# A change to a kernel

A Trainium2 kernel in raw Bass. Each change is traced through the code before it is run; then its result is given, and at the end why.

## The inputs

From the reference program:

~~~python
D_MODEL = 1024
BATCH = 1
SEQ = 512
DEPTH = 1
N_META = 16
BLOCK = 128
PAD = BLOCK - N_META
WINDOW = 128
A_HEADS = 8
A_KV_HEADS = 2
A_HEAD_DIM = 64
B_HEADS = 8
B_HEAD_DIM = 64
B_Q_RANK = 256
B_KV_RANK = 128
IDX_HEADS = 4
IDX_DIM = 64
TOPK_MAX = 256
N_BUCKETS = 32
MAX_DISTANCE = 128
TOTAL_HEADS = A_HEADS + B_HEADS
D_FF = -(-8 * D_MODEL // (3 * 256)) * 256
EPS = 1e-6
NEG = -1e30
IN_WIDTHS = (A_HEADS * A_HEAD_DIM, A_KV_HEADS * A_HEAD_DIM, A_KV_HEADS * A_HEAD_DIM,
             B_Q_RANK, B_KV_RANK, IDX_HEADS * IDX_DIM, IDX_DIM, IDX_HEADS, 2 * D_MODEL)
IN_SPLITS = tuple(sum(IN_WIDTHS[:i + 1]) for i in range(len(IN_WIDTHS) - 1))
D_IN = sum(IN_WIDTHS)
HEAD_DIM = 64
A_HEADS_2 = D_MODEL // 256
A_V_DIM = 2 * HEAD_DIM
A_WIDTH = A_HEADS_2 * A_V_DIM
B_HEADS_2 = D_MODEL // 128
B_KV_HEADS = max(1, B_HEADS_2 // 4)
B_GROUP = B_HEADS_2 // B_KV_HEADS
B_WIDTH = B_HEADS_2 * HEAD_DIM
D_FF_2 = -(-8 * D_MODEL // (3 * 256)) * 256
VA_W = A_WIDTH
def setup_inputs(seed=0):
    out = dict(first_inputs(seed))
    for name, value in second_inputs(seed + 1).items():
        if name != "x":
            out[name + "_2"] = value
    return out
def setup_inputs(seed=0):
    import zlib
    import numpy as np
    out = dict(_drawn_inputs(seed))
    spreads = {}
    factors = {'b_gates': 8.0,
     'q_norm_g': 8.0,
     'kv_norm_g': 4.826,
     'idx_k_ln_g': 3.27,
     'idx_k_ln_b': 5.704,
     'sinks': 8.0,
     'norm_mix_2': 3.536,
     'lambda_q1_2': 8.0,
     'lambda_k1_2': 3.091,
     'subln_gain_2': 6.679,
     'sink_logits_2': 64.0,
     'norm_ffn_2': 4.061,
     'norm_final_2': 8.052,
     'lambda_q2_2': 8.0,
     'lambda_k2_2': 8.0}
    for name, (base, spread) in spreads.items():
        noise = np.random.default_rng([zlib.crc32(name.encode()), seed]).standard_normal(out[name].shape)
        drawn = base * np.exp(spread * noise) if base else spread * noise
        out[name] = jnp.asarray(drawn.astype(out[name].dtype))
    for name, factor in factors.items():
        out[name] = (out[name] * factor).astype(out[name].dtype)
    return out
~~~

## The kernel

This version passes the check below. Parts that the changes do not touch are left out, as marked.

~~~python
from contextlib import ExitStack
import numpy as np
import concourse.bass as bass
from concourse import mybir
F32 = mybir.dt.float32
F32R = mybir.dt.float32r
BF16 = mybir.dt.bfloat16
I32 = mybir.dt.int32
ACT = mybir.ActivationFunctionType
ALU = mybir.AluOpType
AX_X = mybir.AxisListType.X
P = 128
D = 1024
KD = D // P
SEQ = 512
NB = SEQ // P
META = 16
NKEY = META + SEQ
MC = NB
FF = 2816
NFH = FF // P // 2
HD = 64
NH = 8
# ... lines 24 to 27 left out
BUCKETS = 32
QSCALE = HD ** -0.5
LAMBDA0 = 0.8 - 0.6
RSQRT_SEED = float(0x5F3759DF)
NEAR = 2 * P
LEN_A = NEAR + P - 1
LEN_B = NKEY + P - 1
# ... lines 35 to 59 left out
KC = {n: kc for n, _, kc, _ in PHASES}
# ... lines 61 to 70 left out
ROWS = [("attn_norm_g", KD), ("ffn_norm_g", KD), ("final_norm_g", KD), ("norm_mix_2", KD), ("norm_ffn_2", KD),
        ("norm_final_2", KD), ("b_gates", 2 * KD), ("q_norm_g", 2), ("subln_gain_2", 1)]
ROW = {}
NROWS = 0
for _n, _s in ROWS:
    ROW[_n] = NROWS
# ... lines 77 to 79 left out
class Tally:
    def __init__(self, eng, sem):
        self.eng, self.sem, self.n, self.off = eng, sem, 0, 0
    def link(self, ins):
        ins.then_inc(self.sem, 1)
        self.n += 1
        self.eng.wait_ge(self.sem, self.off + self.n)
# ... lines 87 to 113 left out
def build(nc, t, out):
    with ExitStack() as ctx:
        def sem(name):
            return ctx.enter_context(nc.semaphore(name))
# ... lines 118 to 120 left out
        def at(name, shape, offset, dt=F32):
            n = int(np.prod(shape[1:])) * size[dt]
            assert offset + n <= nc.sbuf_usable_end, (name, offset + n - nc.sbuf_usable_end)
            return nc.alloc_sbuf_tensor_at(name, shape, dt, offset=offset), -(-(offset + n) // 32) * 32
        def keep(name, shape, dt=F32):
            tensor, top[0] = at(name, shape, top[0], dt)
            return tensor
        hT = keep("hT", [P, KD, SEQ])
        stage = keep("stage", [P, 2, NFH * P])
# ... lines 130 to 133 left out
        ident = keep("ident", [P, P])
        identb = keep("identb", [P, P], BF16)
        ones = keep("ones", [P, P])
        gvec = keep("gvec", [P, NROWS])
        bhalf = keep("bhalf", [P, 2 * KD])
# ... lines 139 to 141 left out
        tab = keep("tab", [BUCKETS + 1, 2 * NH])
        wuv = keep("wuv", [P, NH * HD])
        wukT = keep("wukT", [P, 4, P])
        metaT = keep("metaT", [P, 2, KD, META])
# ... lines 146 to 149 left out
        st = keep("st", [P, 12, NH])
# ... lines 151 to 153 left out
        lam = keep("lam", [P, 4])
        neglam = keep("neglam", [P, 1])
        gate0 = top[0]
        gate = keep("gate", [P, 2 * KD, SEQ])
        xin, o = at("xin", [P, NB, D], gate0)
        metain, o = at("metain", [META, 2, D], o)
        junk, o = at("junk", [P, D], o)
        wuk, o = at("wuk", [P, NH * HD], o)
        rows, o = at("rows", [NROWS, P], o)
        lam4, o = at("lam4", [P, 4, HD], o)
        lamj, o = at("lamj", [P, HD], o)
        assert o <= top[0]
        hn0 = top[0]
        hn = keep("hn", [P, 2, KD, SEQ], F32R)
        oA, o = at("oA", [P, 2, 4, SEQ], hn0, F32R)
        oB, _ = at("oB", [P, 2, 4, SEQ], o, F32R)
        W3, o = at("W3", [P, 3, NKEY], o)
        PT, o = at("PT", [P, 2, (NB + 1) * P], o)
        lat, o = at("lat", [P, 2, P], o)
        assert o <= top[0]
        W6, o = at("W6", [P, 3, 2, NKEY], gate0)
# ... lines 175 to 180 stand in the diff
        biasB, o = at("biasB", [P, NH, NKEY], o)
        akT, o = at("akT", [P, NKEY], o)
        avn, o = at("avn", [P, NB + 1, P], o)
        cT, o = at("cT", [P, NKEY], o)
        cn, o = at("cn", [P, NB + 1, P], o)
        o1 = o
        bqT, o = at("bqT", [P, 2, SEQ], o)
        bqg, o = at("bqg", [P, 2, 2, SEQ], o, F32R)
        acc, o = at("acc", [P, NB, NKEY], o1)
# ... lines 190 to 199 left out
        on, o4 = at("on", [P, NB, SEQ], o2)
# ... lines 201 to 206 left out
        selm, _ = at("selm", [P, NB, NKEY], o, BF16)
        diag, o6 = at("diag", [P, NB, P], o)
        sq, o6 = at("sq", [P, SEQ], o6)
        sqacc, _ = at("sqacc", [P, 2, SEQ], tail)
        hotA, o5 = at("hotA", [BUCKETS + 1, LEN_A], tail)
        hotB, o5 = at("hotB", [BUCKETS + 1, LEN_B], o5)
        fA, o5 = at("fA", [NH, LEN_A], o5)
        assert o5 <= o
        fB, _ = at("fB", [NH, LEN_B], o1)
# ... lines 216 to 218 left out
        yw, _ = at("yw", [P, NB, SEQ], o)
# ... lines 220 to 229 left out
        yn, _ = at("yn", [P, NB, SEQ], tail)
        W3b, o = at("W3b", [P, 3, META + WIN2], ar0)
        PTb, o = at("PTb", [P, 2, WIN2 + P], o)
        mix, o = at("mix", [P, 2, KD, SEQ], ar0, F32R)
        mix32, _ = at("mix32", [P, 3, SEQ], o)
        hid, o = at("hid", [P, 2, NFH, SEQ], ar0, F32R)
        ft, o = at("ft", [P, 5, SEQ], o)
        assert o <= tail
        hgf, _ = at("hgf", [P, KD, SEQ], hn0)
        yout, _ = at("yout", [P, 2, D], gate0)
        psL = ctx.enter_context(nc.psum_tensor("psL", [P, 2, 512], F32))
        psS = ctx.enter_context(nc.psum_tensor("psS", [P, 4, 512], F32))
        def o_bank(i):
            return psS[:, 1, :] if i == 1 else psL[:, 1, :]
        psT = ctx.enter_context(nc.psum_tensor("psT", [P, 2, 512], F32))
        fA_dram = nc.dram_tensor("bias_by_distance_A", [NH, P, LEN_A + 1], F32).ap()
        fB_dram = nc.dram_tensor("bias_by_distance_B", [NH, P, LEN_B + 1], F32).ap()
        w_in = [sem(f"w_in{b}") for b in range(2)]
        hi = [sem(f"hi{b}") for b in range(2)]
# ... lines 249 to 258 stand in the diff
        diag_ok, bcast, R_ok, ssq_in, ssq_mm = [
            sem(n) for n in "diag_ok bcast R_ok ssq_in ssq_mm".split()]
        nat_t, nat_taken, nat_ok, key_t, key_taken, bqhi, bqlo = [
            sem(n) for n in "nat_t nat_taken nat_ok key_t key_taken bqhi bqlo".split()]
        lg_mm, lg_taken, lg_used = [sem(n) for n in "lg_mm lg_taken lg_used".split()]
        sel_ok, qabs_mm, qabs_ok = [sem(n) for n in "sel_ok qabs_mm qabs_ok".split()]
        th_ok = [sem(f"th_ok{b}") for b in range(2)]
        ph = {}
        for n in ("w1", "la", "df", "w2"):
            ph[n] = {k: sem(f"{n}_{k}") for k in "s neg p pt ptx pv lat o es on".split()}
        oT_mm, oT_taken, o_hi, o_lo = [sem(n) for n in "oT_mm oT_taken o_hi o_lo".split()]
        mix_ok, mix_hi, mix_lo, t_ok, hid_ok, hid_hi, hid_lo = [
            sem(n) for n in "mix_ok mix_hi mix_lo t_ok hid_ok hid_hi hid_lo".split()]
        h_sq, h_sq2, x2_sq, h_gain, hg_hi, hg_lo = [sem(n) for n in "h_sq h_sq2 x2_sq h_gain hg_hi hg_lo".split()]
        biasD_ok, biasW_ok, dist_ok, df_sum, y_sq, lam_e = [
            sem(n) for n in "biasD_ok biasW_ok dist_ok df_sum y_sq lam_e".split()]
        fin_gain, fin_t, fin_ok, fin_out = sem("fin_gain"), sem("fin_t"), sem("fin_ok"), [sem("fin_out0"), sem("fin_out1")]
        block = ctx.enter_context(nc.Block())
        def by_rows(w, k0=0, kc=None):
            v = w.rearrange("(k p) n -> p k n", p=P)
            return v if kc is None else v[:, k0:k0 + kc, :]
        win1, win2 = by_rows(t["w_in"][0]), by_rows(t["w_in_2"][0])
        @block.sync
        def _(sp):
            def load(name, i, b, src, col, piece=0, width=P):
                kc = KC[name]
                slot = stage[:, b, 0:kc * P].rearrange("p (k n) -> p k n", k=kc)
                if piece == 0 and not (name == "kv1" and isinstance(i, int) and i == 0):
                    sp.wait_ge(lo[b], PAIR0[name] + i)
# ... lines 288 to 297 stand in the diff
                load("iq1", 0, n, win1, 1152 + n * P)
            for n in range(4):
                for half in range(2):
                    load("aq1", n // 2, n % 2, win1, (n + 4 * half) * HD, half * HD, HD)
            for n in range(4):
                load("uq1", n // 2, n % 2, by_rows(t["w_uq"][0]), n * P)
            def layer_rest(l, win, gates_at, wa, wb, wo, wg, wu, wd):
                with sp.Fori(0, PAIRS[f"gates{l}"]) as i:
                    for b in range(2):
                        load(f"gates{l}", i, b, win, i * (2 * P) + (gates_at + b * P))
                with sp.Fori(0, PAIRS[f"br{l}"]) as i:
                    load(f"br{l}", i, 0, by_rows(wa), i * P)
                    load(f"br{l}", i, 1, by_rows(wb), i * P)
                with sp.Fori(0, PAIRS[f"out{l}"]) as i:
                    for b in range(2):
                        load(f"out{l}", i, b, by_rows(wo), i * (2 * P) + b * P)
                for half, ab in enumerate("ab"):
# ... lines 315 to 335 left out
            for n in range(NB):
                sp.wait_ge(fin_ok, 2 * n + 2)
                sp.dma_start(out[0, n * P:(n + 1) * P, :], yout[:, n % 2, :]).then_inc(fin_out[n % 2], 16)
            sp.wait_ge(fin_out[0], 32)
            sp.wait_ge(fin_out[1], 32)
        @block.gpsimd
        def _(pool):
# ... lines 343 to 349 left out
            for l, name in enumerate(("sinks", "sink_logits_2")):
                src = t[name]
                pool.dma_start(sinkb[:, l, :], bass.AP(tensor=src.tensor, offset=0, ap=[[0, P], [1, NH]])).then_inc(vec_in, 16)
            pool.dma_start(kvg[:], bass.AP(tensor=t["kv_norm_g"].tensor, offset=0, ap=[[0, P], [1, P]])).then_inc(vec_in, 16)
            for n, name in enumerate(("idx_k_ln_g", "idx_k_ln_b")):
                pool.dma_start(ikg[:, n, :], bass.AP(tensor=t[name].tensor, offset=0, ap=[[0, P], [1, HD]])).then_inc(vec_in, 16)
            for n, name in enumerate(("lambda_q1_2", "lambda_k1_2", "lambda_q2_2", "lambda_k2_2")):
                pool.dma_start(lam4[:, n, :], bass.AP(tensor=t[name].tensor, offset=0, ap=[[0, P], [1, HD]])).then_inc(lam_in, 16)
# ... lines 358 to 362 left out
            pool.wait_ge(fA_ok, 2)
# ... lines 364 to 369 left out
            def low(name, i, b):
                pool.wait_ge(hi[b], PAIR0[name] + i + 1)
                n = KC[name] * P
                pool.tensor_tensor(wl[:, b, 0:n], stage[:, b, 0:n], wh[:, b, 0:n].bitcast(F32), ALU.subtract).then_inc(lo[b], 1)
# ... lines 374 to 391 left out
                    pool.wait_ge(nat_t, 3)
                    pool.wait_ge(dist_ok, 3)
                    pool.memset(biasW[:, :, 0:META], 0.0)
                    pool.memset(biasW[:, :, META + WIN2:], 0.0)
                    for h in range(NH):
                        pool.tensor_scalar(biasW[:, h, META:META + WIN2], tmp[:, 0, 0:WIN2],
                                           -(2.0 ** -(h + 1.0)), None, ALU.mult).then_inc(biasW_ok, 1)
            lows("gates2")
            lows("br2")
# ... lines 401 to 416 stand in the diff
                    act.wait_ge(mm[b], PAIR0[name] + i)
                n = KC[name] * P
                act.activation(wh[:, b, 0:n], stage[:, b, 0:n], ACT.Copy).then_inc(hi[b], 1)
            def high_next(name, i, last):
                if not last:
                    high(name, i + 1, 0)
                elif AFTER[name]:
                    high(AFTER[name], 0, 0)
            def only_high(name):
                if PAIRS[name] == 2:
                    high(name, 0, 1)
                    high_next(name, 0, False)
                elif PAIRS[name] > 2:
                    with act.Fori(0, PAIRS[name] - 1) as i:
                        high(name, i, 1)
# ... lines 432 to 456 stand in the diff
            for k in range(2):
                g = ROW["q_norm_g"] + k
                act.activation(bqg[:, 0, k, :], bqT[:, k, :], ACT.Copy, scale=gvec[:, g:g + 1]).then_inc(bqhi, 1)
            only_high("uq1")
            for u in range(4 * NB):
                K = META + P * (u // 4 + 1)
                act.wait_ge(lg_mm, u + 1)
                if u >= 2:
                    act.wait_ge(lg_used, u - 1)
                src = psS[:, 2 * (u % 2):2 * (u % 2) + 2, :]
                if K > 512:
                    act.activation(relu[:, u % 2, :].rearrange("p (a b) -> p a b", a=2), src[:, :, 0:K // 2], ACT.Relu).then_inc(lg_taken, 1)
                else:
                    act.activation(relu[:, u % 2, 0:K], src[:, 0, 0:K], ACT.Relu).then_inc(lg_taken, 1)
            def gate_part(l, j):
                name, s = f"gates{l}", (j - 3) // 2
                if j >= 3 and j % 2 and s < 2 * KD:
# ... lines 474 to 476 left out
                    act.activation(gate[:, s, :], tmp[:, b, :], ACT.Tanh, bias=bias, scale=0.5).then_inc(th_ok[b], 1)
# ... lines 478 to 483 left out
            def softmax_unit(p, u, tile, col):
                act.wait_ge(p["neg"], u + 1)
                act.activation(tile, tile, ACT.Exp, bias=negm[:, col:col + 1],
                               accum_out=rsum[:, col:col + 1]).then_inc(p["p"], 1)
            def sink_part(p, l, i):
                act.wait_ge(p["es"], 2 * i + 1)
                act.activation(st[:, 3, :], st[:, 2, :], ACT.Exp).then_inc(p["es"], 1)
            def take_pt(p, u, chunks, dst):
# ... lines 492 to 497 left out
                act.activation(dst[:, 0:len(whole) * P], psT[:, 0, 0:len(whole) * P], ACT.Copy).then_inc(p["ptx"], 1)
            def heads_high(m, dst):
                for i in range(NB):
                    act.wait_ge(oT_taken, NB * m + i + 1)
                    act.activation(dst[:, 0, :, i * P:(i + 1) * P],
                                   tmp[:, i % 2, :].rearrange("p (c q) -> p c q", c=4), ACT.Copy).then_inc(o_hi, 1)
# ... lines 504 to 522 left out
            def branches(l):
                name, m0 = f"br{l}", (l - 1) * KD
                def pair(i, last):
# ... lines 526 to 529 left out
                    act.activation(mix[:, 0, bass.ds(i, 1), :], mix32[:, 2, :], ACT.Copy).then_inc(mix_hi, 1)
# ... lines 531 to 534 left out
            def squares_and_gain(name, norm, grow):
                def chunk(i, b):
                    act.wait_ge(ev[b], PAIR0[name] + i + 1)
                    act.wait_ge(h_sq2, 2 * i + (squares_cleared(norm) + b))
                    act.activation(sq[:], hT[:, bass.ds(2 * i + b, 1), :], ACT.Square).then_inc(h_sq, 1)
                    act.activation(hn[:, 0, bass.ds(2 * i + b, 1), :], hT[:, bass.ds(2 * i + b, 1), :], ACT.Copy,
                                   scale=gvec[:, bass.ds(2 * i + (grow + b), 1)]).then_inc(hg_hi, 1)
# ... lines 542 to 549 left out
            def swiglu(name, f0, early=0):
                def pair(i, last, early=False):
# ... lines 552 to 555 left out
                    act.activation(ft[:, 1, :], ft[:, 0, :], ACT.Tanh, scale=0.5).then_inc(t_ok, 1)
# ... lines 557 to 559 left out
                    act.activation(hid[:, 0, bass.ds(i, 1), :], ft[:, 4, :], ACT.Copy).then_inc(hid_hi, 1)
# ... lines 561 to 571 left out
            def chunk1(i, b):
                act.wait_ge(ev[b], PAIR0[name] + i + 1)
                act.wait_ge(h_sq2, 2 * i + (squares_cleared(1) + b))
                act.activation(sq[:], hT[:, bass.ds(2 * i + b, 1), :], ACT.Square).then_inc(h_sq, 1)
                act.wait_ge(h_gain, 2 * i + b + 1)
                act.activation(hn[:, 0, bass.ds(2 * i + b, 1), :], hT[:, bass.ds(2 * i + b, 1), :], ACT.Copy,
                               scale=gvec[:, bass.ds(2 * i + (ROW["norm_mix_2"] + b), 1)]).then_inc(hg_hi, 1)
# ... lines 579 to 596 left out
            for i in range(NB):
                act.wait_ge(y_sq, 2 * i)
                act.activation(sq[:], yn[:, i, :], ACT.Square).then_inc(y_sq, 1)
# ... lines 600 to 617 left out
            def chunk2(i, b):
                act.wait_ge(ev[b], PAIR0[name] + i + 1)
                act.wait_ge(h_sq2, 2 * i + (squares_cleared(3) + b))
                act.activation(sq[:], hT[:, bass.ds(2 * i + b, 1), :], ACT.Square).then_inc(h_sq, 1)
                act.activation(hgf[:, bass.ds(2 * i + b, 1), :], hT[:, bass.ds(2 * i + b, 1), :], ACT.Copy,
                               scale=gvec[:, bass.ds(2 * i + (ROW["norm_final_2"] + b), 1)]).then_inc(fin_gain, 1)
# ... lines 624 to 632 left out
        def _(v):
# ... lines 634 to 636 left out
            def low(name, i, b):
                if name in POOL_LOW:
                    return
                v.wait_ge(hi[b], PAIR0[name] + i + 1)
                n = KC[name] * P
                v.tensor_tensor(wl[:, b, 0:n], stage[:, b, 0:n], wh[:, b, 0:n].bitcast(F32), ALU.subtract).then_inc(lo[b], 1)
            def low_next(name, i, last):
                if not last:
                    low(name, i + 1, 0)
                elif AFTER[name]:
                    low(AFTER[name], 0, 0)
# ... lines 648 to 654 left out
            def rsqrt(x, y, n, parts=P):
                step, bits = rst[0:parts, 0:n], rsti[0:parts, 0:n]
                dv.link(v.tensor_scalar(bits, x.bitcast(I32), 1, None, ALU.logical_shift_right))
                dv.link(v.tensor_scalar(y.bitcast(I32), bits, -1.0, RSQRT_SEED, ALU.mult, ALU.add))
                for _ in range(3):
                    dv.link(v.scalar_tensor_tensor(out=step, in0=y, scalar=-0.5, in1=y, op0=ALU.mult, op1=ALU.mult))
                    dv.link(v.tensor_tensor(step, step, x, ALU.mult))
                    dv.link(v.scalar_tensor_tensor(out=y, in0=step, scalar=1.5, in1=y, op0=ALU.add, op1=ALU.mult))
            def diagonals(dst, r):
# ... lines 664 to 716 stand in the diff
                v.tensor_copy(dst[:, 0:META], psS[:, b, 0:META]).then_inc(ev[b], 1)
            def take_scaled(name, i, b, dst, by, scale=1.0):
                done(name, i, b)
# ... lines 720 to 729 stand in the diff
            low_next("bq1", 0, True)
            take_scaled("bq1", 0, 1, bqT[:, 1, :], R[:])
            v.wait_ge(ev[0], PAIR0["bq1"] + 1)
            v.wait_ge(ev[1], PAIR0["bq1"] + 1)
            dv.link(v.tensor_tensor(sq[:], bqT[:, 0, :], bqT[:, 0, :], ALU.mult))
            dv.link(v.tensor_tensor(tmp[:, 0, :], bqT[:, 1, :], bqT[:, 1, :], ALU.mult))
            v.tensor_tensor(sq[:], sq[:], tmp[:, 0, :], ALU.add).then_inc(ssq_in, 1)
            v.wait_ge(zeros, 1)
            v.wait_ge(nat_t, 1)
            for n, dst in enumerate((cn, ikn, avn)):
                dv.link(v.tensor_copy(dst[:, 0:NB, :], psS[:, n, :].rearrange("p (c f) -> p c f", c=NB)))
                ins = v.tensor_copy(dst[0:META, MC, :], psT[0:META, 0, n * P:(n + 1) * P])
            ins.then_inc(nat_taken, 1)
            v.wait_ge(nat_taken, 1)
            low("iq1", 0, 1)
# ... lines 745 to 757 left out
            v.wait_ge(vec_in, 80)
# ... lines 759 to 784 left out
            for k in range(2):
                g = ROW["q_norm_g"] + k
                v.scalar_tensor_tensor(out=bqg[:, 1, k, :], in0=bqT[:, k, :], scalar=gvec[:, g:g + 1], in1=bqg[:, 0, k, :].bitcast(F32),
                                       op0=ALU.mult, op1=ALU.subtract).then_inc(bqlo, 1)
# ... lines 789 to 794 left out
            v.tensor_copy(wukT[:], psS[:, 2, :].rearrange("p (c f) -> p c f", c=4)).then_inc(key_taken, 1)
            v.wait_ge(bcast, 2)
            v.tensor_copy(sq[:], psT[:, 1, :]).then_inc(R_ok, 1)
# ... lines 798 to 804 left out
            for u in range(4 * NB):
                i, h = divmod(u, 4)
                K = META + P * (i + 1)
# ... lines 808 to 810 left out
                v.scalar_tensor_tensor(out=acc[:, i, 0:K], in0=relu[:, u % 2, 0:K], scalar=iwn[:, i, h:h + 1],
                                       in1=acc[:, i, 0:K] if h else causal[:, NKEY - K:NKEY], op0=ALU.mult, op1=ALU.add).then_inc(lg_used, 1)
            v.wait_ge(lg_used, 4 * NB)
            def gate_part(l, j):
                if j >= 2 and j % 2 == 0 and (j - 2) // 2 < 2 * KD:
# ... lines 816 to 819 left out
                    v.tensor_tensor(tmp[:, b, :], psL[:, b, :], R[:], ALU.mult).then_inc(ev[b], 1)
            best = st[:, 9, :]
            ROUNDS = TOPK // 8
            def top_rounds(j):
                blk, n = divmod(j, ROUNDS // 2)
                K = META + P * (blk + 1)
# ... lines 826 to 830 left out
            def biased(p, u, tile, scores, bias, least, col):
                dv.link(v.tensor_tensor_reduce(out=tile, in0=scores, in1=bias, scale=1.0, scalar=least,
                                               op0=ALU.add, op1=ALU.max, accum_out=mx[:, col:col + 1]))
                v.tensor_scalar(negm[:, col:col + 1], mx[:, col:col + 1], -1.0, None, ALU.mult).then_inc(p["neg"], 1)
            def sink_sum(p, l, i):
                v.wait_ge(p["neg"], NH * (i + 1))
                v.tensor_tensor(st[:, 2, :], sinkb[:, l, :], negm[:, i * NH:(i + 1) * NH], ALU.add).then_inc(p["es"], 1)
            def sink_normed(p, i, dst):
# ... lines 839 to 842 left out
                v.tensor_tensor(dst[:, i, :].rearrange("p (h d) -> p h d", h=NH), psS[:, 2 * (i % 2) + 1, :].rearrange("p (h d) -> p h d", h=NH),
                                spread(st[:, 5, :], HD), ALU.mult).then_inc(p["on"], 1)
            def heads_low(m, dst, gain=None):
                for i in range(NB + 1):
                    if i < NB:
# ... lines 848 to 850 left out
                        if gain is None:
                            v.tensor_copy(tmp[:, i % 2, :], psS[:, i, :]).then_inc(oT_taken, 1)
                        else:
                            v.tensor_scalar(tmp[:, i % 2, :], psS[:, i, :], gain, 1.0 - LAMBDA0, ALU.mult, ALU.mult).then_inc(oT_taken, 1)
                    if i:
                        v.wait_ge(o_hi, NB * m + i)
                        c = slice((i - 1) * P, i * P)
                        v.tensor_tensor(dst[:, 1, :, c], tmp[:, (i - 1) % 2, :].rearrange("p (c q) -> p c q", c=4),
                                        dst[:, 0, :, c].bitcast(F32), ALU.subtract).then_inc(o_lo, 1)
# ... lines 860 to 862 left out
            for j in range(len(units) + 4):
                if j < len(units):
                    i, h, _, W, _ = units[j]
# ... lines 866 to 878 left out
            for h in range(NH):
                v.wait_ge(qabs_mm, h + 1)
                v.tensor_scalar(qabs[:, h, :], psL[:, h % 2, :], QSCALE, None, ALU.mult).then_inc(qabs_ok, 1)
            units = list(latent_units())
            p = ph["la"]
            for j in range(len(units) + 6):
                if j < len(units):
                    i, h, K, _ = units[j]
# ... lines 887 to 891 left out
                if j >= 5 and (j - 5) % NH == NH - 1:
# ... lines 893 to 896 left out
                    v.tensor_tensor(on[:, i, :].rearrange("p (h d) -> p h d", h=NH), o_bank(i).rearrange("p (h d) -> p h d", h=NH),
                                    spread(st[:, 5, :], HD), ALU.mult).then_inc(p["on"], 1)
                if 3 <= j < len(units) + 3:
# ... lines 900 to 903 left out
                    v.tensor_copy(lat[:, u % 2, :], psL[:, 0, 0:P]).then_inc(p["lat"], 1)
            heads_low(1, oB)
            def branches(l):
                name, m0 = f"br{l}", (l - 1) * KD
                def pair(i, last):
                    low(name, i, 1)
                    done(name, i, 0)
                    v.scalar_tensor_tensor(out=mix32[:, 0, :], in0=gate[:, bass.ds(i, 1), :], scalar=1.0, in1=psL[:, 0, :],
                                           op0=ALU.add, op1=ALU.mult).then_inc(ev[0], 1)
                    low_next(name, i, last)
                    done(name, i, 1)
                    v.scalar_tensor_tensor(out=mix32[:, 1, :], in0=gate[:, bass.ds(i + KD, 1), :], scalar=1.0, in1=psL[:, 1, :],
                                           op0=ALU.add, op1=ALU.mult).then_inc(ev[1], 1)
                    for b in range(2):
                        v.wait_ge(ev[b], PAIR0[name] + i + 1)
                    v.tensor_tensor(mix32[:, 2, :], mix32[:, 0, :], mix32[:, 1, :], ALU.add).then_inc(mix_ok, 1)
                    v.wait_ge(mix_hi, m0 + i + 1)
                    v.tensor_tensor(mix[:, 1, bass.ds(i, 1), :], mix32[:, 2, :], mix[:, 0, bass.ds(i, 1), :].bitcast(F32),
                                    ALU.subtract).then_inc(mix_lo, 1)
# ... lines 923 to 953 left out
            def swiglu(name, f0, head=None):
                def pair(i, last, head=None):
                    low(name, i, 1)
                    if head:
# ... lines 958 to 961 left out
                        v.tensor_copy(R[:], psT[:, 1, :]).then_inc(R_ok, 1)
                        v.wait_ge(R_ok, head[1])
                    done(name, i, 0)
                    v.tensor_tensor(ft[:, 0, :], psL[:, 0, :], R[:], ALU.mult).then_inc(ev[0], 1)
# ... lines 966 to 970 left out
                    v.tensor_tensor(ft[:, 3, :], psL[:, 1, :], R[:], ALU.mult).then_inc(ev[1], 1)
# ... lines 972 to 974 left out
                    v.tensor_tensor(hid[:, 1, bass.ds(i, 1), :], ft[:, 4, :], hid[:, 0, bass.ds(i, 1), :].bitcast(F32), ALU.subtract).then_inc(hid_lo, 1)
# ... lines 976 to 984 left out
            def add_down(name, i, b):
                done(name, i, b)
                n = bass.ds(2 * i + b, 1)
                v.tensor_tensor(hT[:, n, :], hT[:, n, :], psL[:, b, :], ALU.add).then_inc(ev[b], 1)
# ... lines 989 to 1000 left out
            def end_chunk(i, b):
# ... lines 1002 to 1009 left out
                v.tensor_tensor(sqacc[:, 1, :], sqacc[:, 1, :], tmp[:, 0, :], ALU.add).then_inc(x2_sq, 1)
# ... lines 1011 to 1036 left out
            v.tensor_copy(R[:], psT[:, 1, :]).then_inc(R_ok, 1)
# ... lines 1038 to 1053 left out
            v.tensor_tensor(tmp[:, 0, 0:WIN2], tmp[:, 0, 0:WIN2], dist[:, NEAR:NEAR + WIN2], ALU.add).then_inc(dist_ok, 1)
# ... lines 1055 to 1058 left out
            v.tensor_copy(van[0:META, MC, :], psT[0:META, 0, :]).then_inc(nat_taken, 1)
            v.wait_ge(nat_t, 3)
            v.tensor_copy(vbn[:, 0:NB, :], psS[:, 0, :].rearrange("p (c f) -> p c f", c=NB))
            v.tensor_copy(vbn[0:META, MC, :], psT[0:META, 1, 0:P]).then_inc(nat_taken, 1)
# ... lines 1063 to 1070 left out
            for j in range(16 + 4):
# ... lines 1072 to 1081 left out
                if 1 <= j < 17:
# ... lines 1083 to 1087 left out
                    v.scalar_tensor_tensor(out=W6[:, u % 3, 0, :], in0=W6[:, u % 3, 1, :], scalar=st[:, 6, 1:2], in1=W6[:, u % 3, 0, :],
                                           op0=ALU.mult, op1=ALU.add).then_inc(df_sum, 1)
                if j >= 4 and (j - 4) % 4 == 3:
# ... lines 1091 to 1093 left out
                    v.tensor_tensor(yn[:, i, :].rearrange("p (h d) -> p h d", h=4), psL[:, i % 2, :].rearrange("p (h d) -> p h d", h=4),
                                    spread(st[:, 7, 0:4], P), ALU.mult).then_inc(p["on"], 1)
            for i in range(NB):
                v.wait_ge(y_sq, 2 * i + 1)
                v.tensor_reduce(st[:, 8 + i // 2, 4 * (i % 2):4 * (i % 2) + 4], sq[:].rearrange("p (h d) -> p h d", h=4), AX_X, ALU.add).then_inc(y_sq, 1)
# ... lines 1099 to 1107 left out
            for j in range(len(units) + 5):
                if j < len(units):
                    i, h, _, n, _, _, b, _ = units[j]
                    W = n + META
# ... lines 1112 to 1140 left out
            for n in range(NB):
                if n >= 2:
                    v.wait_ge(fin_out[n % 2], 16)
                for half in range(2):
                    v.wait_ge(fin_t, 2 * n + half + 1)
                    v.tensor_scalar(yout[:, n % 2, half * 512:(half + 1) * 512], psS[:, 2 * (n % 2) + half, :], rs[:, n:n + 1], None,
                                    ALU.mult).then_inc(fin_ok, 1)
        @block.tensor
        def _(pe):
            def product(name, i, b, x, meta=None, made=None):
                pe.wait_ge(lo[b], PAIR0[name] + i + 1)
# ... lines 1152 to 1165 stand in the diff
                    product(name, first, 0, x, made=made)
                    product(name, first, 1, x)
                    first += 1
                if PAIRS[name] - first > 2:
                    with pe.Fori(first, PAIRS[name]) as i:
                        for b in range(2):
                            product(name, i, b, x, meta=meta)
                else:
                    for i in range(first, PAIRS[name]):
                        for b in range(2):
                            product(name, i, b, x, meta=meta)
            def sums(which, col):
                for n in range(NB):
                    ins = pe.matmul(psT[:, 1, col + n:col + n + 1], which[:, n * P:(n + 1) * P], ones[:, 0:1], start=True, stop=True)
                return ins
# ... lines 1181 to 1217 stand in the diff
                ins = pe.transpose(psT[0:META, 0, n * P:(n + 1) * P], src[:, 0:META], ident[:])
            ins.then_inc(nat_t, 1)
            products("iq1", hn)
            pe.wait_ge(ssq_in, 1)
            pe.wait_ge(R_ok, 1)
            sums(sq, 0).then_inc(ssq_mm, 1)
            products("aq1", hn)
            pe.wait_ge(nat_ok, 2)
            pe.wait_ge(nat_taken, 1)
            for n, src in enumerate((cn, ikn)):
                for c in range(NB):
                    pe.transpose(psS[:, n, c * P:(c + 1) * P], src[:, c, :], ident[:])
                pe.transpose(psT[:, 0, n * META:(n + 1) * META], src[0:META, MC, :], ident[0:META, 0:META])
            pe.wait_ge(wuk_in, 32)
            for c in range(4):
                ins = pe.transpose(psS[:, 2, c * P:(c + 1) * P], wuk[:, c * P:(c + 1) * P], ident[:])
# ... lines 1234 to 1239 left out
            for u in range(4 * NB):
                i, h = divmod(u, 4)
                K = META + P * (i + 1)
# ... lines 1243 to 1293 left out
            for j in range(len(units) + 3):
                if j < len(units):
                    i, h, k0, W, _ = units[j]
# ... lines 1297 to 1299 left out
                    pe.matmul(psS[:, 2 * (j % 2), 0:W], aqT[r, h % 4, i * P:(i + 1) * P], akT[r, k0:k0 + W], start=True, stop=True).then_inc(p["s"], 1)
# ... lines 1301 to 1321 left out
            for h in range(NH):
# ... lines 1323 to 1325 left out
                pe.matmul(psL[:, h % 2, :], wukT[r, h // 2, :], qT[r, h // 2, :], start=True, stop=True).then_inc(qabs_mm, 1)
# ... lines 1327 to 1331 left out
            for j in range(len(units) + 5):
                if j < len(units):
                    i, h, K, _ = units[j]
# ... lines 1335 to 1348 left out
                if j >= 4 and j - 4 < len(units):
# ... lines 1350 to 1354 left out
                    pe.matmul(o_bank(i)[:, h * HD:(h + 1) * HD], lat[:, u % 2, :], wuv[:, h * HD:(h + 1) * HD], start=True, stop=True).then_inc(p["o"], 1)
# ... lines 1356 to 1445 left out
            for j in range(len(units) + 4):
                if j < len(units):
                    i, h, lo_c, W, wcol, mcol, _, _ = units[j]
# ... lines 1449 to 1511 left out
~~~

## The check

Each version is built for the chip and then run in the instruction-level simulator with its race detector on. The run must end, and the outputs must be finite and agree with the reference within bounds. A version can fail by a data race, a semaphore race, a deadlock, NaN or inf, wrong values, a read of memory that it has not written, or a refusal by the build. The simulator fills memory that was never written with NaN and refuses most reads of bytes that still belong to an earlier tile.

## Change 1, to the kernel above

~~~diff
--- before.py
+++ after.py
@@ -175,6 +175,7 @@
         PT2, o = at("PT2", [P, 2, (NB + 1) * P], o)
         assert o <= hn0
         ar0 = top[0]
+        squares, _ = at("squares", [P, D], ar0)
         aqT, o = at("aqT", [P, 4, SEQ], ar0)
         biasA, o = at("biasA", [P, NH, NEAR], o)
         qabs, _ = at("qabs", [P, NH, SEQ], ar0)
@@ -249,10 +250,11 @@
         lo = [sem(f"lo{b}") for b in range(2)]
         mm = [sem(f"mm{b}") for b in range(2)]
         ev = [sem(f"ev{b}") for b in range(2)]
+        x_in = [sem(f"x_in{q}") for q in range(4)]
         dve_own = sem("dve_own")
         pool_own = sem("pool_own")
-        x_in, meta_in, rows_in, tab_in, vec_in, wuk_in, lam_in, lam_sum = [
-            sem(n) for n in "x_in meta_in rows_in tab_in vec_in wuk_in lam_in lam_sum".split()]
+        meta_in, g1_in, rows_in, tab_in, vec_in, wuk_in, lam_in, lam_sum = [
+            sem(n) for n in "meta_in g1_in rows_in tab_in vec_in wuk_in lam_in lam_sum".split()]
         consts, zeros, gvec_t, gvec_ok, x_t, x_taken, xhi, xlo, x_sq, meta_sq, meta_ok, meta_t, metaT_ok = [
             sem(n) for n in "consts zeros gvec_t gvec_ok x_t x_taken xhi xlo x_sq meta_sq meta_ok meta_t metaT_ok".split()]
         f_mm, fA_ok, f_out, bias_in = [sem(n) for n in "f_mm fA_ok f_out bias_in".split()]
@@ -288,10 +290,23 @@
                     if name in ("kv1", "bq1", "kv2", "qa2"):
                         sp.wait_ge(mm[b], PAIR0[name] + i)
                 sp.dma_start(slot[:, :, piece:piece + width], src[:, :, bass.ds(col, width)]).then_inc(w_in[b], 16)
-            for n in range(NB):
-                sp.dma_start(xin[:, n, :], t["x"][0, n * P:(n + 1) * P, :]).then_inc(x_in, 16)
-            for n, col in enumerate((1024, 1408, 512, 640)):
-                load("kv1", n // 2, n % 2, win1, col)
+            kv_cols = (1024, 1408, 512, 640)
+            XQ = D // 4
+            for q in range(4):
+                sp.dma_start(xin[:, :, q * XQ:(q + 1) * XQ], t["x"][0].rearrange("(n p) d -> p n d", p=P)[:, :, q * XQ:(q + 1) * XQ]).then_inc(x_in[q], 16)
+                if q == 0:
+                    load("kv1", 0, 0, win1, kv_cols[0])
+            load("kv1", 0, 1, win1, kv_cols[1])
+            for name, n in ROWS[1:]:
+                src = t[name].rearrange("a (k p) -> (a k) p", p=P) if len(t[name].shape) == 2 else t[name].rearrange("(k p) -> k p", p=P)
+                sp.dma_start(rows[ROW[name]:ROW[name] + n, :], src).then_inc(rows_in, 16)
+            sp.dma_start(tab[0:BUCKETS, :], t["rel_bias"]).then_inc(tab_in, 16)
+            sp.dma_start(hotA[:], t["hot_a"]).then_inc(tab_in, 16)
+            sp.dma_start(hotB[:], t["hot_b"]).then_inc(tab_in, 16)
+            for n in range(2, 4):
+                load("kv1", 1, n % 2, win1, kv_cols[n])
+            sp.dma_start(wuk[:], t["w_uk"][0].rearrange("c h d -> c (h d)")).then_inc(wuk_in, 16)
+            sp.dma_start(wuv[:], t["w_uv"][0].rearrange("c h d -> c (h d)")).then_inc(wuk_in, 16)
             for n in range(2):
                 load("bq1", 0, n, win1, 768 + n * P)
             for n in range(2):
@@ -401,16 +416,9 @@
         @block.scalar
         def _(act):
             act.preload_act_table(ACT.Exp)
-            for name, n in ROWS:
-                src = t[name].rearrange("a (k p) -> (a k) p", p=P) if len(t[name].shape) == 2 else t[name].rearrange("(k p) -> k p", p=P)
-                act.dma_start(rows[ROW[name]:ROW[name] + n, :], src).then_inc(rows_in, 16)
-            act.dma_start(tab[0:BUCKETS, :], t["rel_bias"]).then_inc(tab_in, 16)
-            act.dma_start(hotA[:], t["hot_a"]).then_inc(tab_in, 16)
-            act.dma_start(hotB[:], t["hot_b"]).then_inc(tab_in, 16)
+            act.dma_start(rows[0:KD, :], t["attn_norm_g"].rearrange("a (k p) -> (a k) p", p=P)).then_inc(g1_in, 16)
             act.dma_start(metain[:, 0, :], t["meta_tokens"]).then_inc(meta_in, 16)
             act.dma_start(metain[:, 1, :], t["meta_tokens_2"]).then_inc(meta_in, 16)
-            act.dma_start(wuk[:], t["w_uk"][0].rearrange("c h d -> c (h d)")).then_inc(wuk_in, 16)
-            act.dma_start(wuv[:], t["w_uv"][0].rearrange("c h d -> c (h d)")).then_inc(wuk_in, 16)
             def high(name, i, b):
                 act.wait_ge(w_in[b], 16 * (LOAD0[name] + LOADS[name]) + i * (16 * LOADS[name]))
                 if not (name == "kv1" and isinstance(i, int) and i == 0):
@@ -432,25 +440,30 @@
                         high_next(name, i, False)
                 high(name, PAIRS[name] - 1, 1)
                 high_next(name, PAIRS[name] - 1, True)
-            act.wait_ge(x_in, 16 * NB)
-            for n in range(NB):
-                if n:
-                    act.wait_ge(x_sq, n)
-                act.activation(junk[:], xin[:, n, :], ACT.Square, accum_out=st[:, 0, n:n + 1]).then_inc(x_sq, 1)
             act.wait_ge(meta_in, 32)
-            act.wait_ge(x_sq, NB)
             for n in range(2):
                 if n:
                     act.wait_ge(meta_sq, n)
                 act.activation(junk[0:META, :], metain[:, n, :], ACT.Square, accum_out=st[0:META, 1, n:n + 1]).then_inc(meta_sq, 1)
-            act.wait_ge(lam_sum, 1)
-            act.activation(lam[:, 2:4], lam[:, 0:2], ACT.Exp).then_inc(lam_e, 1)
-            high("kv1", 0, 0)
-            act.wait_ge(gvec_ok, 1)
             for k in range(KD):
+                act.wait_ge(x_t, k + 1)
+                act.activation(hT[:, k, :], psS[:, k % 4, :], ACT.Copy).then_inc(x_taken, 1)
+                if k == 1:
+                    high("kv1", 0, 0)
+                if k == 0:
+                    act.wait_ge(gvec_ok, 1)
                 act.wait_ge(x_taken, k + 1)
                 g = ROW["attn_norm_g"] + k
                 act.activation(hn[:, 0, k, :], hT[:, k, :], ACT.Copy, scale=gvec[:, g:g + 1]).then_inc(xhi, 1)
+            act.wait_ge(meta_sq, 2)
+            for q in range(4):
+                act.wait_ge(x_in[q], 16)
+            for n in range(2):
+                if n:
+                    act.wait_ge(x_sq, n)
+                act.activation(junk[:], xin[:, n, :], ACT.Square, accum_out=st[:, 0, n:n + 1]).then_inc(x_sq, 1)
+            act.wait_ge(lam_sum, 1)
+            act.activation(lam[:, 2:4], lam[:, 0:2], ACT.Exp).then_inc(lam_e, 1)
             for name in ("kv1", "bq1", "iq1", "aq1"):
                 only_high(name)
             act.wait_ge(ssq_in, 1)
@@ -664,53 +677,63 @@
                 for n in range(NB):
                     ins = v.tensor_scalar(dst[:, n, :], ident[:], r[:, n:n + 1], None, ALU.mult)
                 return ins
+            def x_low(k):
+                g = ROW["attn_norm_g"] + k
+                v.wait_ge(xhi, k + 1)
+                v.scalar_tensor_tensor(out=hn[:, 1, k, :], in0=hT[:, k, :], scalar=gvec[:, g:g + 1],
+                                       in1=hn[:, 0, k, :].bitcast(F32), op0=ALU.mult, op1=ALU.subtract).then_inc(xlo, 1)
             v.wait_ge(gvec_t, 1)
-            v.tensor_copy(gvec[:], psT[:, 0, 0:NROWS]).then_inc(gvec_ok, 1)
+            v.tensor_copy(gvec[:, 0:KD], psT[:, 1, 0:KD]).then_inc(gvec_ok, 1)
             v.wait_ge(gvec_ok, 1)
-            b0 = ROW["b_gates"]
-            dv.link(v.tensor_scalar(bhalf[:], gvec[:, b0:b0 + 2 * KD], 0.5, None, ALU.mult))
-            v.wait_ge(lam_in, 64)
-            dv.link(v.tensor_tensor_reduce(out=lamj[:], in0=lam4[:, 0, :], in1=lam4[:, 1, :], scale=1.0, scalar=0.0,
-                                           op0=ALU.mult, op1=ALU.add, accum_out=lam[:, 0:1]))
-            v.tensor_tensor_reduce(out=lamj[:], in0=lam4[:, 2, :], in1=lam4[:, 3, :], scale=1.0, scalar=0.0,
-                                   op0=ALU.mult, op1=ALU.add, accum_out=lam[:, 1:2]).then_inc(lam_sum, 1)
-            v.wait_ge(f_mm, 1)
-            v.tensor_copy(fA[:], psL[0:NH, 0, 0:LEN_A]).then_inc(fA_ok, 1)
-            v.wait_ge(f_mm, 2)
-            v.tensor_copy(fB[:, 0:512], psL[0:NH, 1, :])
-            v.tensor_copy(fB[:, 512:LEN_B], psT[0:NH, 1, 0:LEN_B - 512]).then_inc(fA_ok, 1)
             v.wait_ge(meta_sq, 2)
             dv.link(v.tensor_scalar(st[0:META, 1, 2:4], st[0:META, 1, 0:2], 1.0 / D, EPS, ALU.mult, ALU.add))
             rsqrt(st[0:META, 1, 2:4], rs[0:META, 0:2], 2, META)
+            x_low(0)
+            low("kv1", 0, 0)
+            x_low(1)
             for n in range(2):
                 v.tensor_scalar(metain[:, n, :], metain[:, n, :], rs[0:META, n:n + 1], None, ALU.mult).then_inc(meta_ok, 1)
-            v.wait_ge(meta_ok, 2)
-            for k in range(KD + 1):
-                if k < KD:
-                    v.wait_ge(x_t, k + 1)
-                    v.tensor_copy(hT[:, k, :], psS[:, k % 4, :]).then_inc(x_taken, 1)
-                if k:
-                    g = ROW["attn_norm_g"] + k - 1
-                    v.wait_ge(xhi, k)
-                    v.scalar_tensor_tensor(out=hn[:, 1, k - 1, :], in0=hT[:, k - 1, :], scalar=gvec[:, g:g + 1],
-                                           in1=hn[:, 0, k - 1, :].bitcast(F32), op0=ALU.mult, op1=ALU.subtract).then_inc(xlo, 1)
+            for k in range(2, KD):
+                x_low(k)
+            v.wait_ge(gvec_t, 2)
+            v.tensor_copy(gvec[:, KD:], psT[:, 1, KD:NROWS]).then_inc(gvec_ok, 1)
+            v.wait_ge(gvec_ok, 2)
             v.wait_ge(meta_t, 1)
             for l, name in enumerate(("attn_norm_g", "norm_mix_2")):
                 ins = v.tensor_tensor(metaT[:, l, :, :], psT[:, 0, l * P:(l + 1) * P].rearrange("p (k m) -> p k m", k=KD),
                                       spread(gvec[:, ROW[name]:ROW[name] + KD], META), ALU.mult)
             ins.then_inc(metaT_ok, 1)
-            v.wait_ge(x_sq, NB)
+            v.wait_ge(lam_in, 64)
+            dv.link(v.tensor_tensor_reduce(out=lamj[:], in0=lam4[:, 0, :], in1=lam4[:, 1, :], scale=1.0, scalar=0.0,
+                                           op0=ALU.mult, op1=ALU.add, accum_out=lam[:, 0:1]))
+            dv.link(v.tensor_tensor_reduce(out=lamj[:], in0=lam4[:, 2, :], in1=lam4[:, 3, :], scale=1.0, scalar=0.0,
+                                           op0=ALU.mult, op1=ALU.add, accum_out=lam[:, 1:2]))
+            v.memset(lamj[:, 0:1], 0.0).then_inc(lam_sum, 1)
+            for q in range(4):
+                v.wait_ge(x_in[q], 16)
+            for n in range(2, NB):
+                dv.link(v.tensor_tensor_reduce(out=squares[:], in0=xin[:, n, :], in1=xin[:, n, :], scale=1.0, scalar=0.0,
+                                               op0=ALU.mult, op1=ALU.add, accum_out=st[:, 0, n:n + 1]))
+            v.wait_ge(x_sq, 2)
             dv.link(v.tensor_scalar(st[:, 0, 4:8], st[:, 0, 0:4], 1.0 / D, EPS, ALU.mult, ALU.add))
             rsqrt(st[:, 0, 4:8], rs[:, 0:4], 4)
             v.wait_ge(consts, 1)
             diagonals(diag, rs[:, 0:4]).then_inc(diag_ok, 1)
-            v.wait_ge(lam_e, 1)
-            dv.link(v.tensor_tensor(neglam[:], lam[:, 3:4], lam[:, 2:3], ALU.subtract))
-            dv.link(v.tensor_scalar(neglam[:], neglam[:], -LAMBDA0, None, ALU.add))
-            low("kv1", 0, 0)
+            low("kv1", 0, 1)
             v.wait_ge(bcast, 1)
             v.tensor_copy(R[:], psT[:, 1, :]).then_inc(R_ok, 1)
             v.wait_ge(R_ok, 1)
+            def start_rest():
+                b0 = ROW["b_gates"]
+                dv.link(v.tensor_scalar(bhalf[:], gvec[:, b0:b0 + 2 * KD], 0.5, None, ALU.mult))
+                v.wait_ge(f_mm, 1)
+                v.tensor_copy(fA[:], psS[0:NH, 2, 0:LEN_A]).then_inc(fA_ok, 1)
+                v.wait_ge(f_mm, 2)
+                v.tensor_copy(fB[:, 0:512], psS[0:NH, 3, :])
+                v.tensor_copy(fB[:, 512:LEN_B], psT[0:NH, 0, 0:LEN_B - 512]).then_inc(fA_ok, 1)
+                v.wait_ge(lam_e, 1)
+                dv.link(v.tensor_tensor(neglam[:], lam[:, 3:4], lam[:, 2:3], ALU.subtract))
+                dv.link(v.tensor_scalar(neglam[:], neglam[:], -LAMBDA0, None, ALU.add))
             def take_keys(name, i, b, dst):
                 done(name, i, b)
                 v.tensor_tensor(dst[:, META:NKEY], psL[:, b, :], R[:], ALU.mult)
@@ -720,10 +743,13 @@
                 v.scalar_tensor_tensor(out=dst, in0=psL[:, b, :], scalar=scale, in1=by, op0=ALU.mult, op1=ALU.mult).then_inc(ev[b], 1)
             keys = [bkvT[:], ikwT[:], akT[:], avT[:]]
             for i in range(2):
-                low("kv1", i, 1)
+                if i:
+                    low("kv1", i, 1)
                 take_keys("kv1", i, 0, keys[2 * i])
                 low_next("kv1", i, i == 1)
                 take_keys("kv1", i, 1, keys[2 * i + 1])
+                if i == 0:
+                    start_rest()
             v.wait_ge(f_out, 32)
             low("bq1", 0, 1)
             take_scaled("bq1", 0, 0, bqT[:, 0, :], R[:])
@@ -1152,14 +1178,16 @@
                 if not (name == "kv1" and isinstance(i, int) and i == 0):
                     pe.wait_ge(ev[b], PAIR0[name] + i)
                 kc = KC[name]
-                if meta is not None:
-                    for k in range(kc):
-                        pe.matmul(psS[:, b, 0:META], stage[:, b, k * P:(k + 1) * P], metaT[:, meta, k, :], start=k == 0, stop=k == kc - 1)
                 for k in range(kc):
                     if made:
                         pe.wait_ge(made[0], made[1] + k + 1)
                     for n, (w, part) in enumerate(((wh, 0), (wh, 1), (wl, 0))):
                         ins = pe.matmul(psL[:, b, :], w[:, b, k * P:(k + 1) * P], x[:, part, k, :], start=k + n == 0, stop=k == kc - 1 and n == 2)
+                if meta is not None:
+                    if name == "kv1":
+                        pe.wait_ge(metaT_ok, 1)
+                    for k in range(kc):
+                        ins = pe.matmul(psS[:, b, 0:META], stage[:, b, k * P:(k + 1) * P], metaT[:, meta, k, :], start=k == 0, stop=k == kc - 1)
                 ins.then_inc(mm[b], 1)
             def products(name, x, first=0, meta=None, made=None):
                 if made:
@@ -1181,37 +1209,38 @@
             def spread_rms(bank, d):
                 return pe.matmul(psT[:, bank, :], ones[:], d.rearrange("p n c -> p (n c)"), start=True, stop=True)
             pe.wait_ge(consts, 1)
-            pe.wait_ge(rows_in, 16 * len(ROWS))
-            pe.transpose(psT[:, 0, 0:NROWS], rows[:], ident[0:NROWS, 0:NROWS]).then_inc(gvec_t, 1)
-            pe.wait_ge(tab_in, 48)
-            pe.matmul(psL[0:NH, 0, 0:LEN_A], tab[:, 0:NH], hotA[:], start=True, stop=True).then_inc(f_mm, 1)
-            pe.matmul(psL[0:NH, 1, :], tab[:, NH:2 * NH], hotB[:, 0:512], start=True, stop=True)
-            pe.matmul(psT[0:NH, 1, 0:LEN_B - 512], tab[:, NH:2 * NH], hotB[:, 512:LEN_B], start=True, stop=True).then_inc(f_mm, 1)
-            pe.wait_ge(x_in, 16 * NB)
+            pe.wait_ge(g1_in, 16)
+            pe.transpose(psT[:, 1, 0:KD], rows[0:KD, :], ident[0:KD, 0:KD]).then_inc(gvec_t, 1)
             for k in range(KD):
+                if k % 2 == 0:
+                    pe.wait_ge(x_in[k // 2], 16)
                 if k >= 4:
                     pe.wait_ge(x_taken, k - 3)
                 for n in range(NB):
                     ins = pe.transpose(psS[:, k % 4, n * P:(n + 1) * P], xin[:, n, k * P:(k + 1) * P], ident[:])
                 ins.then_inc(x_t, 1)
-            pe.wait_ge(gvec_ok, 1)
             pe.wait_ge(meta_ok, 2)
             for l in range(2):
                 for k in range(KD):
                     c = l * P + k * META
                     ins = pe.transpose(psT[:, 0, c:c + META], metain[:, l, k * P:(k + 1) * P], ident[0:META, 0:META])
             ins.then_inc(meta_t, 1)
-            pe.wait_ge(fA_ok, 2)
+            pe.wait_ge(rows_in, 16 * (len(ROWS) - 1))
+            pe.wait_ge(gvec_ok, 1)
+            pe.transpose(psT[:, 1, 0:NROWS], rows[:], ident[0:NROWS, 0:NROWS]).then_inc(gvec_t, 1)
+            product("kv1", 0, 0, hn, meta=0, made=(xlo, 0))
             pe.wait_ge(diag_ok, 1)
             spread_rms(1, diag).then_inc(bcast, 1)
-            pe.wait_ge(metaT_ok, 1)
-            product("kv1", 0, 0, hn, meta=0, made=(xlo, 0))
             product("kv1", 0, 1, hn, meta=0)
+            pe.wait_ge(tab_in, 48)
+            pe.matmul(psS[0:NH, 2, 0:LEN_A], tab[:, 0:NH], hotA[:], start=True, stop=True).then_inc(f_mm, 1)
+            pe.matmul(psS[0:NH, 3, :], tab[:, NH:2 * NH], hotB[:, 0:512], start=True, stop=True)
+            pe.matmul(psT[0:NH, 0, 0:LEN_B - 512], tab[:, NH:2 * NH], hotB[:, 512:LEN_B], start=True, stop=True).then_inc(f_mm, 1)
             products("kv1", hn, first=1, meta=0)
             products("bq1", hn)
             pe.wait_ge(ev[1], PAIR0["kv1"] + 2)
             pe.wait_ge(ev[0], PAIR0["kv1"] + 2)
-            pe.wait_ge(metaT_ok, 1)
+            pe.wait_ge(fA_ok, 2)
             for n, src in enumerate((bkvT, ikwT, avT)):
                 for c in range(NB):
                     pe.transpose(psS[:, n, c * P:(c + 1) * P], src[:, META + c * P:META + (c + 1) * P], ident[:])
~~~

### Trace

1. Hunks in order.
   - `squares` [P, D], 4096 bytes at `ar0`.
   - `x_in` becomes four semaphores; `g1_in` is new.
   - sync: x in four column quarters; rows 1.., `tab`, `hotA`, `hotB`, `wuk` and `wuv` move here.
   - scalar: its DMAs shrink to gain 1 and meta. It now copies PSUM to `hT`, and squares only x blocks 0 and 1.
   - vector: `gvec` in two pieces, `x_low`, squares of blocks 2 and 3, `lam_sum` on a memset, `start_rest` with fA/fB read from psS 2, psS 3 and psT 0.
   - tensor: meta matmuls after the main ones, two `gvec_t` transposes, table products after the second product.

2. Does `squares` hit live data? It covers the first 4096 of `aqT`'s 8192 bytes; `biasA` starts beyond `aqT`, and `hn` ends at or before `ar0`. Its writes are `dv.link`ed, so each finishes before Vector goes on. `aqT`, `qabs`, `mix` and `W3b` are later users. Only scratch is written there, and nothing reads it back.

3. DMA counts. `ROWS[1:]` has 8 entries, so `rows_in` reaches 128 = `16 * (len(ROWS) - 1)`. `tab_in` is 48, `wuk_in` 32, `meta_in` 32, `g1_in` 16, each `x_in[q]` 16. Every wait printed takes the full total of its semaphore, so no mixture of partial DMA increments can satisfy one. The Trainium skill's DMA page warns of exactly that mixture when two transfers share a count; with one semaphore per quarter, a wait for quarter 0 cannot be met by quarter 1.

4. Quarter geometry. XQ = 256, so quarter q holds column chunks 2q and 2q+1 of all four blocks. PE waits `x_in[k // 2]` at k = 0, 2, 4, 6 and transposes `xin[:, n, k*P:(k+1)*P]`; k = 5 reads columns 640..767, in quarter 2. The destination has partitions in dim 0 and 1 KiB runs. Covered.

5. The x loop, with Scalar as the new consumer. k = 0: PE writes psS bank 0, `x_t` 1; Scalar copies `hT[:, 0]`, `x_taken` 1. It waits `gvec_ok` 1, then its own `x_taken` 1, before writing `hn`, `xhi` 1. k = 4: PE waits `x_taken` 1 before bank 0 again; k = 7 waits 4 for bank 3. Vector's `x_low(k)` waits `xhi` k+1, and Scalar had awaited `x_taken` k+1 before that, so `hT` is complete. Both engines may read that SBUF data, and no bank is shared at one time.

6. Can the start deadlock? PE first needs `consts` and `g1_in`, then `gvec_t` 1. Vector copies 8 columns, `gvec_ok` 1. Scalar needs `meta_in`, does two squares, and enters its loop. At k = 1 `high("kv1", 0, 0)` needs `w_in[0]`, whose load is second on sync. Vector needs `meta_sq` 2, then `xhi` 1, `hi[0]`, `xhi` 2, then issues meta scaling. PE reaches `meta_ok` 2 after all eight chunks, which depend only on Scalar. Scalar's loop does not wait on Vector after `gvec_ok`. No cycle here.

7. Second gain transpose: PE waits `rows_in` 128 and `gvec_ok` 1 before overwriting psT bank 1, so the first copy is finished. `gvec_t` 2 releases columns 8..66. Meta transposes sit in psT bank 0, so Vector's read of bank 1 does not collide. `metaT` then reads bank 0 after `meta_t` 1. PE next touches psT bank 1 in `spread_rms`, after `diag_ok`, which Vector gives after `gvec_ok` 2.
   Is a later Scalar read of `gvec` beyond column 8 ordered, given only `gvec_ok` 1 there? Scalar waits `ssq_in` 1, which Vector raises long after waiting `gvec_ok` 2. Ordered.

8. `rs` reuse. Meta scaling reads `rs[0:META, 0:2]`; the wait `meta_ok` 2 on Vector is gone. The later `rsqrt` into `rs[:, 0:4]` follows `meta_t` 1, which PE gives only after `meta_ok` 2. The write-after-read has a chain.

9. Squares. Scalar waits `meta_sq` 2 before reusing `junk`, all four `x_in`, and `x_sq` 1 between its two. It writes `st[:, 0, 0:2]`; Vector writes `st[:, 0, 2:4]`, linked. Vector waits `x_sq` 2 before the mean. All four columns exist; `tensor_tensor_reduce` reads two SBUF inputs at the same start partition. The expression is the same sum of squares.

10. Lambda. Both reductions are linked, then the memset of `lamj[:, 0:1]` raises `lam_sum`; Scalar's Exp reads finished `lam[:, 0:2]`. Scalar waits there before `high("kv1", 0, 1)`. Vector raises `lam_sum` before waiting `hi[1]` in `low("kv1", 0, 1)`. `lam_e` is awaited later, in `start_rest`. No cycle.

11. Product kv1 (0,0): `made=(xlo, 0)` waits `xlo` 1..8. Meta matmuls then write psS bank 0; `xlo` 8 implies all `x_taken`, so banks 0..3 are free. `metaT_ok` is awaited. `ins` is the last meta matmul, so `mm[0]` covers the `stage` reads, and sync waits `mm[b]` for kv1 before reloading. PE then waits `diag_ok`, which needs nothing from the product. `lo[1]` comes before Vector waits `bcast`, so product (0,1) proceeds.

12. Table products. psS 2 and 3 were last read as x chunks 6 and 7, done by `xlo` 8; psT 0 was released by `metaT_ok`. 383, 512 and 143 columns fit. Vector reads bank 2 after `f_mm` 1 while PE writes bank 3: different banks. PE's pair 1 uses psL and psS 0/1 and waits `ev[b]` 1. The transposes into psS 0..2 and psT 0 wait `fA_ok` 2.
    `start_rest` comes after `take_keys("kv1", 0, 1)`, so `f_mm` 2 needs only product (0,1) and `tab_in`, whose DMAs precede sync's blocking `load("kv1", 1, ...)`. No cycle.

13. Do the first key outputs now overwrite `hotA`/`hotB` before PE reads them? `bkvT` and `ikwT` are written before or alongside the table products, whereas the old order finished those first. The addresses of `bkvT`, `ikwT` and `avT` are in left-out lines; only `akT` is printed, clear of `tail`. The overlap cannot be shown. `diag` begins at `o`, and `assert o5 <= o` keeps it off the tables and `fA`. `fB` at `o1` shares bytes with `bqT`, still guarded by `f_out` 32 before bq1.

14. Meta order for kv2: the meta matmuls move later within the product and still precede `mm`; the sync wait names kv2 and qa2. `metaT` for layer 2 was covered by the kv1 wait. psL and psS are separate banks, so the accumulation groups do not clear each other.

15. Region at `gate0`: `xin`, `metain`, `rows` and `wuk` are read before gate work. Vector's `xin` reads are linked, and PE's read of `rows` ends with `gvec_t` 2, which Vector awaits. Nothing remains open there.

16. Weighing: no printed line yields a fault. The riskiest new access is the table products in psS 2/3 and psT 0 between kv1 pairs; `xlo` 8, `metaT_ok` and `fA_ok` 2 close it. The residual risk is the unprinted placement of the key buffers against `hotA`/`hotB`. The forecast is a pass.

Verdict before the run: it passes the check (chance of passing: 80 in 100).

### Result

The version passed the check.

## Why change 1 passed

A near version failed with a semaphore race:

~~~text
SemaphoreRace: PE (I-5399) waits for semaphore $112 x_in >= 16, which can be met by SP (I-150) (incremented it to 16) and also by SP (I-154) (incremented it to 64): on hardware the wait may pass after either.
~~~

From that version to this one:

~~~diff
--- before.py
+++ after.py
@@ -251,8 +251,9 @@
         mm = [sem(f"mm{b}") for b in range(2)]
         ev = [sem(f"ev{b}") for b in range(2)]
+        x_in = [sem(f"x_in{q}") for q in range(4)]
         dve_own = sem("dve_own")
         pool_own = sem("pool_own")
-        x_in, meta_in, g1_in, rows_in, tab_in, vec_in, wuk_in, lam_in, lam_sum = [
-            sem(n) for n in "x_in meta_in g1_in rows_in tab_in vec_in wuk_in lam_in lam_sum".split()]
+        meta_in, g1_in, rows_in, tab_in, vec_in, wuk_in, lam_in, lam_sum = [
+            sem(n) for n in "meta_in g1_in rows_in tab_in vec_in wuk_in lam_in lam_sum".split()]
         consts, zeros, gvec_t, gvec_ok, x_t, x_taken, xhi, xlo, x_sq, meta_sq, meta_ok, meta_t, metaT_ok = [
             sem(n) for n in "consts zeros gvec_t gvec_ok x_t x_taken xhi xlo x_sq meta_sq meta_ok meta_t metaT_ok".split()]
@@ -293,5 +294,5 @@
             XQ = D // 4
             for q in range(4):
-                sp.dma_start(xin[:, :, q * XQ:(q + 1) * XQ], t["x"][0].rearrange("(n p) d -> p n d", p=P)[:, :, q * XQ:(q + 1) * XQ]).then_inc(x_in, 16)
+                sp.dma_start(xin[:, :, q * XQ:(q + 1) * XQ], t["x"][0].rearrange("(n p) d -> p n d", p=P)[:, :, q * XQ:(q + 1) * XQ]).then_inc(x_in[q], 16)
                 if q == 0:
                     load("kv1", 0, 0, win1, kv_cols[0])
@@ -456,5 +457,6 @@
                 act.activation(hn[:, 0, k, :], hT[:, k, :], ACT.Copy, scale=gvec[:, g:g + 1]).then_inc(xhi, 1)
             act.wait_ge(meta_sq, 2)
-            act.wait_ge(x_in, 64)
+            for q in range(4):
+                act.wait_ge(x_in[q], 16)
             for n in range(2):
                 if n:
@@ -708,5 +710,6 @@
                                            op0=ALU.mult, op1=ALU.add, accum_out=lam[:, 1:2]))
             v.memset(lamj[:, 0:1], 0.0).then_inc(lam_sum, 1)
-            v.wait_ge(x_in, 64)
+            for q in range(4):
+                v.wait_ge(x_in[q], 16)
             for n in range(2, NB):
                 dv.link(v.tensor_tensor_reduce(out=squares[:], in0=xin[:, n, :], in1=xin[:, n, :], scale=1.0, scalar=0.0,
@@ -1211,5 +1214,5 @@
             for k in range(KD):
                 if k % 2 == 0:
-                    pe.wait_ge(x_in, 16 * (k // 2 + 1))
+                    pe.wait_ge(x_in[k // 2], 16)
                 if k >= 4:
                     pe.wait_ge(x_taken, k - 3)
~~~

The easiest place to break is the split of x into four column quarters, because PE starts on a quarter while later ones are still in flight. `then_inc(x_in[q], 16)` with `pe.wait_ge(x_in[k // 2], 16)` keeps it right: each semaphore has one DMA, so 16 means that quarter has landed, including columns 0 to 255 before chunks 0 and 1.

The near version put all four transfers on one `x_in` and waited `16 * (k // 2 + 1)`. Its message says that PE's wait for `x_in >= 16` can be met by SP I-150 (to 16) and also by SP I-154 (to 64). The four quarter DMAs are the increments of that semaphore; the two named are likely the first and the last. The rule is in the message and on the Trainium skill's DMA page: up to 16 DMA engines post separately, and with two DMAs in flight on one semaphore a later one's early increments can fill the count. A chip could then transpose a quarter not fully landed (not run). The full-count waits `act.wait_ge(x_in, 64)` and `v.wait_ge(x_in, 64)` are not named in the message; this version replaces each with four waits of 16.

The trace in hindsight. Step 3 decided it: one semaphore per quarter, which is what the near version lacked. It overstates one thing: "Every wait printed takes the full total of its semaphore" is false, since `v.wait_ge(fin_out[n % 2], 16)` takes 16 of 32, though it holds for the semaphores listed there. Step 6, "which depend only on Scalar", is false: PE also waits `x_in[k // 2]`, and Scalar waits `gvec_ok` from Vector; no cycle follows. Step 13 is right that `akT` is clear of `tail`: `akT` ends 35392 bytes past `ar0`, and `assert o <= tail` after `ft` puts `tail` at least 55296 bytes past it. The places of `bkvT`, `ikwT` and `avT` are left out. The pass settles, for the simulator, that doubt about overwriting `hotA` and `hotB`.

To carry over. When a load is split into several DMAs so that a consumer can start on the first piece, check that each piece waited for separately has its own semaphore while the pieces are in flight together; a shared one is then safe to wait on only at the full total.
